# A change to a kernel

A Trainium2 kernel in raw Bass. Each change is traced through the code before it is run; then its result is given, and at the end why.

## The inputs

From the reference program:

~~~python
D_MODEL = 1024
BATCH = 1
SEQ = 256
DEPTH = 2
CTX_LEN = 256
GRID_W = 64
N_MIXERS = 2
N_HEADS = 8
HEAD_DIM = 64
V_DIM = 2 * HEAD_DIM
QK_WIDTH = N_HEADS * 2 * HEAD_DIM
V_WIDTH = N_HEADS * V_DIM
ROPE_THETA = 10000.0
ROPE_PAIRS = HEAD_DIM // 4
N_FOURIER_GROUPS = 4
FOURIER_GROUP = D_MODEL // N_FOURIER_GROUPS
D_FF = 2816
N_MOD = 9
Q_BLOCK = 128
EPS = 1e-6
N_ATTN_LAYERS = (DEPTH + N_MIXERS - 1) // N_MIXERS
N_FOURIER_LAYERS = DEPTH // N_MIXERS
DEPTH_2 = 1
CHUNK = 64
SB_BLOCK = 128
SB_HEADS = 8
SB_HEAD_DIM = 64
SB_WIDTH = SB_HEADS * SB_HEAD_DIM
RET_HEADS = 8
RET_QK_DIM = 64
RET_V_DIM = 128
RET_QK_WIDTH = RET_HEADS * RET_QK_DIM
RET_V_WIDTH = RET_HEADS * RET_V_DIM
IN_COLS = 3 * SB_WIDTH + 2 * RET_QK_WIDTH + 2 * RET_V_WIDTH
N_BRANCHES = 2
ROPE_BASE = 10000.0
N_GROUPS = 4
EXPERTS_PER_GROUP = 4
N_EXPERTS = N_GROUPS * EXPERTS_PER_GROUP
TOP_K_IN_GROUP = 2
D_FF_EXPERT = 512
_drawn_inputs = setup_inputs
def setup_inputs(seed=0):
    out = dict(first_inputs(seed))
    for name, value in second_inputs(seed + 1).items():
        if name != "x":
            out[name + "_2"] = value
    return out
def setup_inputs(seed=0):
    import zlib
    import numpy as np
    out = dict(_drawn_inputs(seed))
    spreads = {}
    factors = {'attn_q_g': 3.68,
     'attn_k_g': 4.026,
     'attn_lam_q1': 3.816,
     'attn_lam_k1': 5.071,
     'attn_lam_q2': 3.929,
     'attn_lam_k2': 8.0,
     'norm_mix_g_2': 2.679,
     'b_gate_2': 6.304,
     'ret_norm_g_2': 5.062,
     'norm_ffn_g_2': 3.184,
     'b_group_router_2': 4.149,
     'b_expert_router_2': 4.061,
     'norm_final_g_2': 2.841}
    for name, (base, spread) in spreads.items():
        noise = np.random.default_rng([zlib.crc32(name.encode()), seed]).standard_normal(out[name].shape)
        drawn = base * np.exp(spread * noise) if base else spread * noise
        out[name] = __import__('jax').numpy.asarray(drawn.astype(out[name].dtype))
    for name, factor in factors.items():
        out[name] = (out[name] * factor).astype(out[name].dtype)
    return out
~~~

## The kernel

This version passes the check below. Parts that the changes do not touch are left out, as marked.

~~~python
from contextlib import ExitStack
import numpy as np
import concourse.bass as bass
from concourse import mybir
F32 = mybir.dt.float32
F32R = mybir.dt.float32r
ALU = mybir.AluOpType
ACT = mybir.ActivationFunctionType
AX_X = mybir.AxisListType.X
P = 128
D = 1024
KD = D // P
# ... lines 13 to 19 left out
U = 4
# ... lines 21 to 23 left out
MOD_W = 256
MOD_UNITS = N_MOD * D // MOD_W
MOD_NEED = 2 * D // MOD_W
MOD_FIRST = 3 * D // MOD_W
MOD_BOTH = 2 * D // MOD_W
MOD_LATE = 8
MOD_JOBS = 2 * MOD_UNITS - MOD_FIRST + MOD_BOTH - MOD_LATE
# ... lines 31 to 51 left out
N_GROUPS = 4
IN_GROUP = 4
ONE_BLOCK = 2
QUARTERED = 1
STEPS = 6
WIDE_USERS = 8 * P + 6
EXP_FF = 512
BIG = 1e30
# ... lines 60 to 65 stand in the diff
HALF_UP = UP_SLABS // 2
SMALL = 4
THIRD = 5
ROOT_MEAN = 1.0 / 32
assert ROOT_MEAN ** 2 * D == 1.0
QUART = 6
QUARTER = P // 4
HALF = P // 2
XG_SLOTS = 3 * P
# ... lines 75 to 118 left out
CONST = {}
# ... lines 120 to 122 left out
    CONST[_name] = (_at, _n)
# ... lines 124 to 136 left out
def make_constants():
    c = np.zeros((P, N_CONST), np.float32)
    def put(name, a):
        at, n = CONST[name]
# ... lines 141 to 150 left out
    before = (i[:, None] < i[None, :]).astype(np.float32)
    put("keep", np.concatenate([before, np.ones((P, P)), before], 1))
    put("first", np.tile(np.array([4.0, 3.0, 2.0, 1.0]), (P, 1)))
# ... lines 154 to 242 left out
def build(nc, t, out):
    ph = phases()
# ... lines 245 to 248 left out
    with ExitStack() as ctx:
        place = [-(-nc.sbuf_base // TURN) * TURN]
        def sb(name, width, dt=F32, parts=P, at=None):
            where = place[0] if at is None else at
            if at is None:
                place[0] += 32 * -(-width // 8)
                assert place[0] <= 229344 - 32, (name, place[0])
            return nc.alloc_sbuf_tensor_at(name, [parts, width], dt, offset=where)
# ... lines 257 to 260 left out
        SLOT = KD * P
# ... lines 262 to 266 left out
        xs_at = place[0]
# ... lines 268 to 278 left out
        cst_at = place[0]
# ... lines 280 to 329 left out
        A = At(region)
# ... lines 331 to 354 left out
        A = At(region)
        A.at = modw_at
# ... lines 357 to 364 left out
        A = At(region)
# ... lines 366 to 378 left out
        router_at = A.at - 4 * (KD * 20) - 96
        yr = sb("yr", HEADS * SEQ, at=region)
        ret_sq = sb("ret_sq", HEADS * SEQ, at=sq_at)
        A = At(region)
        uhi = A("uhi", 2 * D, F32R)
        ulo = A("ulo", 2 * D, F32R)
        xghi = A("xghi", KD * XG_SLOTS, F32R)
        xglo = A("xglo", KD * XG_SLOTS, F32R)
        xg_small = A("xg_small", KD * P)
# ... lines 388 to 393 left out
        order = A("order", N_GROUPS * IN_GROUP + 1, mybir.dt.int32)
# ... lines 395 to 397 left out
        x_tok = sb("x_tok", 2 * D, at=sq_at)
        pmat = sb("pmat", 2 * SLOTS, F32R, at=rv_at)
        sg_small = sb("sg_small", SEQ, at=rv_at + 4 * (2 * SLOTS))
        hf_small = sb("hf_small", SEQ, at=rv_at + 4 * (2 * SLOTS + SEQ))
# ... lines 402 to 404 left out
        hf_third = sb("hf_third", SEQ, at=rv_at + 4 * (2 * SLOTS + 2 * SEQ))
        assert 2 * SLOTS + 3 * SEQ <= 2 * BOTH + 2 * BOTH and 5 * SEQ <= 2 * SLOTS
# ... lines 407 to 413 stand in the diff
            return ps[parts, 512 * b + first:512 * b + first + n]
        rope_table = cst[:, CONST["cosA"][0]:CONST["cosA"][0] + 2 * SEQ]
        modps = bank(7).rearrange("p (b c) -> p b c", c=2)
        landed = [sem(f"landed{u}") for u in range(U)]
# ... lines 418 to 424 left out
        mod_landed = [sem(f"mod_landed{s}") for s in range(U)]
# ... lines 426 to 447 left out
            return 32 + 16 * TILES * (n // TILES + 1)
        ret_shifted = in_x[0:2]
# ... lines 450 to 456 stand in the diff
        csil_ready = sem("csil_ready")
        eps_ready = sem("eps_ready")
# ... lines 459 to 463 left out
        moe_hi = sem("moe_hi")
        moe_lo = sem("moe_lo")
        moe_used = sem("moe_used")
# ... lines 467 to 481 left out
        def tn2(name, n=0):
            return tn(name, 2 * n).rearrange("p (h n) -> p h n", h=2)
# ... lines 484 to 497 left out
        def lanes(t):
            return 3 if t < IN_GROUP else 2
# ... lines 500 to 507 left out
        def wide_in(t):
            if t >= IN_GROUP:
                return (2, 3)
            return (0,) if t == ONE_BLOCK else (0, 1)
# ... lines 512 to 517 left out
        def silu_through(t, b):
            order = (0, SMALL, THIRD, 1) if t == 0 else blocks_in(t)
# ... lines 520 to 528 left out
        def up_pair(t, c):
            return up_at(t) + c
        def down_pair(t, c):
            return up_at(t + 1) + (UP_SLABS if t + 1 < STEPS else 0) + c
        def down_third(t, c):
            return up_at(t + 1) + (UP_SLABS if t + 1 < IN_GROUP else 0) + c
        def pair_slab(i, lane):
            j = (2 * i + lane) % RAWS
            return (raw if j < U else raw_more)[:, j % U * SLOT:(j % U + 1) * SLOT]
        def picked_slab(i, picked):
            j = 2 * i % RAWS
            return (raw if j < U else raw_more)[:, bass.ds(j % U * SLOT + picked, SLOT)]
# ... lines 541 to 549 stand in the diff
                SPLIT.append((b, i))
                USED[b, i] = len(USED) + 1
        def used_narrow(b, first):
            for i in range(first, first + HALF_UP):
                USED[b, i] = len(USED) + 1
        for t_ in range(STEPS + 1):
            for first in ((0, HALF_UP) if t_ < STEPS else ()):
                early = t_ == first == 0
                for c_ in range(HALF_UP if early else 0):
# ... lines 559 to 569 left out
        split_no = {x: q for q, x in enumerate(SPLIT)}
        THIRD_USED = {i: n for (b_, i), n in USED.items() if b_ in (THIRD, QUART)}
        def parts_through(q):
            return q + (3 if q else 2)
        def due(used):
            return next((q for q in range(RING, len(SPLIT)) if USED[SPLIT[q - RING]] >= used), len(SPLIT))
        def due_in(t, used):
            return min(due(used), split_no[wide_in(t + 1)[0], up_pair(t + 1, 0)] if t + 1 < STEPS else len(SPLIT))
        def written(t, b, c):
# ... lines 579 to 592 stand in the diff
        Y_ORDER = (0, 1, 2)
        PLACES = {0: 0, 1: 1, 2: 2, 3: 2}
        WEIGHTS = {0: 0, 1: 1, 2: 2, 3: 2, SMALL: 5, THIRD: 6, QUART: 7}
# ... lines 596 to 625 left out
        def turned_pair(q):
            return bank(4 + q % 2).rearrange("p (k h f) -> p k h f", k=2, h=2)
        def token_pair(x, q):
            return x[:, :].rearrange("p (h k f) -> p k h f", h=2, k=KD)[:, 2 * q:2 * q + 2]
# ... lines 630 to 632 left out
        def col(name, k=0):
            at = VEC[name] + k
            return cols[:, at:at + 1]
# ... lines 636 to 737 left out
        S = {}
# ... lines 739 to 776 left out
        def _(sp):
            def mod_unit(l, m, dst, landed_):
                sp.dma_start(dst.rearrange("p (k n) -> p k n", k=KD), k128(t["w_mod"][l])[:, :, bass.ds(m * MOD_W, MOD_W)]).then_inc(landed_, 16)
            def slab(r, u, nk, src, first=False):
                if not first:
                    sp.wait_ge(lo_ready, U * (r - 1) + u + 1)
                sp.dma_start(raw[:, u * SLOT:u * SLOT + nk * P].rearrange("p (k n) -> p k n", k=nk), src).then_inc(landed[u], 16)
# ... lines 784 to 810 left out
            def shifts_ret(name):
                def before(c):
# ... lines 813 to 827 left out
            def mod_load(r, u, lowest, jobs=range(MOD_JOBS)):
# ... lines 829 to 843 left out
                if job < 2 * MOD_BOTH + U:
                    if slot % 2:
                        sp.wait_ge(mod_rows, 5)
                    else:
                        sp.wait_ge(mod_jobs, 2 * MOD_BOTH - 2 + slot)
# ... lines 849 to 853 left out
            def late_units(js):
                for j in js:
                    if j == 0:
                        sp.wait_ge(slab_done, U * ph["l0f1.down2"][0])
                    if j == 4:
                        sp.wait_ge(mod_jobs, MOD_JOBS)
# ... lines 860 to 969 left out
            sp.wait_ge(slab_done, U * (ph["wout"][0] + 2))
            experts = {}
            def expert_at(t_, lane, ready):
                rank, p = rank_of(t_, lane), turn_of(t_, lane)
                p += N_GROUPS * rank + (1 if rank else 0)
                sp.wait_ge(S["rt_order"], ready)
                experts[t_, lane] = sp.value_load(order[0:1, p:p + 1], min_val=0, max_val=N_GROUPS * IN_GROUP - 1)
            def expert_rows(w, t_, lane):
                return w[0].rearrange("e (k p) n -> p e k n", p=P)[:, bass.ds(experts[t_, lane], 1)]
            def pair_load(i, lane, src):
                before = i - U
                if before >= 0:
                    splits = [split_no[b, before] for b in range(4) if (b, before) in split_no and (b in (1, lane) or b == 2 + lane)]
                    if splits:
                        sp.wait_ge(moe_lo, parts_through(max(splits)))
                    if lane and (SMALL, before) in USED:
# ... lines 986 to 995 stand in the diff
                if t_ == lane == 0 and c < 2:
                    for j, half_landed in enumerate((pair_landed(c, 0)[0], landed[0] if c else S["in_dft"])):
                        sp.dma_start(pair_slab(c, 0)[:, j * 512:(j + 1) * 512], w[:, :, 2 * c + j:2 * c + j + 1].rearrange("p a k n -> p (a k n)")).then_inc(half_landed, 16)
                    return
                src = w[:, :, 2 * (c % 4):2 * (c % 4) + 2].rearrange("p a k n -> p (a k) n")
                third_load(up_pair(t_, c), src) if lane == 2 else pair_load(up_pair(t_, c), lane, src)
            def down_load(t_, c, lane):
# ... lines 1003 to 1023 stand in the diff
            sp.wait_ge(S["fin_out"], 1)
            sp.dma_start(out[0, 0:P, :], out_t[:, 0:D]).then_inc(out_done, 16)
            sp.wait_ge(out_done, 32)
        @block.scalar
        def _(act):
            link_at = [0]
            def link(ins):
                link_at[0] += 1
                ins.then_inc(act_link, 1)
                act.wait_ge(act_link, link_at[0])
            def split_hi(r, u, nk, wait_done=True, at=0):
                act.wait_ge(landed[u], 16 * r + 16)
                if wait_done:
                    act.wait_ge(slab_done, U * (r - 1) + u + 1)
                nc.scalar.activation(hi[:, u * PITCH + at:u * PITCH + at + nk * P], raw[:, u * SLOT:u * SLOT + nk * P], ACT.Copy).then_inc(hi_ready, 1)
# ... lines 1039 to 1069 left out
            def mod_scale(r, u, lowest):
                if U * lowest < 2 * MOD_BOTH:
                    return
                act.wait_ge(mod_landed[u], 16 * r + 16 * (1 - 2 * MOD_BOTH // U + (0 if u % 2 else MOD_BOTH // 2)))
# ... lines 1074 to 1077 left out
            def row_copy(batch):
# ... lines 1079 to 1084 left out
                nc.scalar.activation(row_buffer(batch), bank(BATCH_BANK[batch], MOD_W), ACT.Copy).then_inc(mod_rows_copied, 1)
            def hidden_pair(r, p, T, j, split0, split1, part=None):
# ... lines 1087 to 1090 left out
                nc.scalar.activation(chunk(hhi, j, part=part or tok(T)), hf[:, p * BOTH:p * BOTH + T], ACT.Copy).then_inc(hhi_ready, 1)
                split1()
            def late_hi(late, k):
                s, gain, set_ = late
                if s == FOURIER_NORM:
                    nc.scalar.activation(chunk(nhi, k, part=X_COLS), chunk(xs, k, part=X_COLS), ACT.Copy, scale=gain(k)).then_inc(S["xf_ready"], 1)
# ... lines 1097 to 1099 left out
                nc.scalar.activation(chunk(nhi, k, part=X_COLS), chunk(xs, k, part=X_COLS), ACT.Copy, scale=gain(k)).then_inc(nhi_ready, 1)
            def hidden_pair_late(r, p, h, j, split0, split1):
# ... lines 1102 to 1105 left out
                nc.scalar.activation(chunk(hhi, j, part=H_COLS), hf[:, p * BOTH:p * BOTH + SEQ], ACT.Copy).then_inc(hhi_ready, 1)
                split1()
            def finish_hi(s, k):
# ... lines 1109 to 1112 left out
                nc.scalar.activation(fin_rest(k), out.bitcast(F32), ACT.Identity, scale=-1.0, bias=shift).then_inc(nhi_ready, 1)
# ... lines 1114 to 1232 left out
            def q_square(h):
# ... lines 1234 to 1241 left out
                nc.scalar.activation(q_pair(h)[:, 0:SEQ], bank(h % U, SEQ), ACT.Copy, scale=col("q_g")).then_inc(evacuated, 1)
# ... lines 1243 to 1245 left out
            def q_root():
                act.wait_ge(S["qk_var"], 4)
                nc.scalar.activation(tq[:, BOTH:BOTH + 4 * HEADS], tr[:, BOTH:BOTH + 4 * HEADS], ACT.Sqrt, scale=1.0 / 64).then_inc(S["qk_rstd"], 1)
# ... lines 1249 to 1256 left out
            def keep_v(c, half):
# ... lines 1258 to 1262 left out
                nc.scalar.activation(dst, bank(half).rearrange("p (t n) -> p t n", t=2), ACT.Copy).then_inc(evacuated, 1)
# ... lines 1264 to 1267 left out
            def exps(n):
# ... lines 1269 to 1271 left out
                for c in range(2):
                    ti = 2 * (n % 2) + c
                    nc.scalar.activation(ee[:, ti * BOTH:(ti + 1) * BOTH], bank(4 + ti), ACT.Exp, bias=mx[:, ti:ti + 1],
                                         scale=q_scale(n)[:, c:c + 1], accum_out=rsum[:, ti:ti + 1]).then_inc(S["exp_done"], 1)
            def turned_copy(n):
# ... lines 1277 to 1281 left out
                nc.scalar.activation(dst, bank(weight_bank(n)).rearrange("p (k n) -> p k n", k=4), ACT.Copy).then_inc(S["at_copied"], 1)
# ... lines 1283 to 1289 left out
            def o_hi(h):
                act.wait_ge(S["on_turned"], h + 1)
                nc.scalar.activation(chunk(nhi, h, part=slice(0, SEQ)), bank(TURN_BANK[h % TILES], SEQ), ACT.Copy, scale=gqk[:, 0:1]).then_inc(S["on_hi"], 1)
# ... lines 1293 to 1332 left out
            for g in range(FOURIER_GROUPS):
                act.wait_ge(S["y_done"], 2 * g + 1)
                nc.scalar.activation(spectrum(yt_hi, g, 0), bank(SPEC_BANK[g][0], SPEC_W), ACT.Copy, scale=rstd[:, 0:1]).then_inc(S["y_copied"], 1)
                act.wait_ge(S["y_done"], 2 * g + 2)
                nc.scalar.activation(spectrum(yt_hi, g, 1), bank(SPEC_BANK[g][1], SPEC_W), ACT.Copy, scale=rstd[:, 1:2]).then_inc(S["y_copied"], 1)
            def freq_hi(g, n):
                act.wait_ge(S["f_done"], n)
                nc.scalar.activation(frequencies(hhi, g), bank(FREQ_BANK[g], SEQ + 1), ACT.Copy).then_inc(S["f_hi"], 1)
                act.wait_ge(S["f_hi"], 2 * g + 1)
                nc.scalar.activation(chunk(hhi, FOURIER_GROUPS + g, part=H_COLS)[0:P - 1], turned_tokens(hhi, g), ACT.Copy).then_inc(S["f_hi"], 1)
# ... lines 1343 to 1345 left out
            nc.scalar.activation(edge_hi[:, :], bank(EDGE_BANK, SEQ, 0, slice(0, FOURIER_GROUPS)), ACT.Copy).then_inc(S["y_copied"], 1)
# ... lines 1347 to 1352 left out
            def rows_hi(k):
                act.wait_ge(nt_ready, scaled_before(6) + k + 1)
                nc.scalar.activation(chunk(nhi, k, part=slice(0, SEQ)), nt[:, (k % 2) * BOTH:(k % 2) * BOTH + SEQ], ACT.Copy).then_inc(nhi_ready, 1)
# ... lines 1356 to 1358 left out
            def beside(T):
                for c in range(4):
                    if T == SBO_AT[c]:
                        act.wait_ge(S["sbo_done"], c + 1)
                        nc.scalar.activation(chunk(nhi, c, part=X_COLS), bank(6, SEQ), ACT.Copy).then_inc(S["sb_hi"], 1)
# ... lines 1364 to 1398 left out
            def ret_hi(h):
                act.wait_ge(S["mix_full"], h + 1)
                nc.scalar.activation(chunk(nhi, h, part=X_COLS), yr[:, h * SEQ:(h + 1) * SEQ], ACT.Copy).then_inc(S["ro_hi"], 1)
# ... lines 1402 to 1405 left out
            def mix_hi(c):
                act.wait_ge(S["gate_raw"], c + 1)
                nc.scalar.activation(chunk(nhi, c, part=slice(0, SEQ)), gates[:, c * SEQ:(c + 1) * SEQ], ACT.Copy).then_inc(S["mix_hi"], 1)
# ... lines 1409 to 1411 left out
            for q in range(4):
# ... lines 1413 to 1416 left out
                nc.scalar.activation(token_pair(uhi, q), turned_pair(q), ACT.Copy).then_inc(S["xt_hi"], 1)
            act.wait_ge(var_ready, 15)
            act.wait_ge(S["xt_sq"], 8)
            for h in range(2):
                root = nc.scalar.activation(tn("inv", 2)[:, h:h + 1], tn("ss", 8)[:, 6 + h:7 + h], ACT.Sqrt, bias=tn("mean", 2)[:, h:h + 1], scale=1.0 / D)
# ... lines 1422 to 1426 left out
            def gather_hi(k, first):
                act.wait_ge(S["g_ps"], (0 if first else KD) + k + 1)
# ... lines 1429 to 1436 stand in the diff
                    act.wait_ge(S["m_hidden"], blocks_before(t_))
                else:
                    act.wait_ge(S["ws_ready"], 2 if b > 3 else 1)
                at = 5 * WEIGHTS[b] + 4
                nc.scalar.activation(sg_of(b), gate_of(b), ACT.Silu, scale=wslot[:, at:at + 1]).then_inc(S["m_silu"], 1)
            def hidden_hi(t_, b):
                act.wait_ge(S["m_turned"], blocks_through(t_, third_in(t_) if b > 3 else b))
                turned = turned_of(b).rearrange("p (q n) -> p q n", q=4) if b == QUART else turned_of(b)
                nc.scalar.activation(mh_of(0, t_, b), turned, ACT.Copy).then_inc(S["mh_hi_done"], 1)
            def half_slab_hi(i, j):
                act.wait_ge(pair_landed(i, 0)[0], 48)
                if j:
                    act.wait_ge(landed[0], 16 * (ph["wout"][0] + 3)) if i else act.wait_ge(S["in_dft"], 64)
                at = slice(j * 512, (j + 1) * 512)
                nc.scalar.activation(ring(True, i)[:, at], pair_slab(i, 0)[:, at], ACT.Copy).then_inc(moe_hi, 1)
            def moe_split_hi(q, picked):
                b, i = SPLIT[q]
                for lane in ((0, 1) if b == 1 else (b // 3,)):
                    act.wait_ge(*pair_landed(i, lane))
                if q >= RING:
                    act.wait_ge(moe_used, USED[SPLIT[q - RING]])
                src = picked_slab(i, picked) if b == 1 else pair_slab(i, b // 3)
                nc.scalar.activation(ring(True, q), src, ACT.Copy).then_inc(moe_hi, 1)
            def y_hi(b):
                act.wait_ge(moe_used, USED[b, down_pair(IN_GROUP - 1, DOWN_SLABS - 1)])
                for n in range(2):
                    at = side(b) * D + n * 512
                    nc.scalar.activation(uhi[:, at:at + 512], bank(Y_BANK[b] + n), ACT.Copy).then_inc(S["yo_hi"], 1)
            act.wait_ge(S["rt_order"], 1)
            picked = act.value_load(order[0:1, 4:5], min_val=0, max_val=SLOT)
# ... lines 1467 to 1469 left out
            for i in range(1, 4):
                gather_hi(2 * i, True)
                gather_hi(2 * i + 1, True)
                if i == 1:
                    for j in range(2):
# ... lines 1475 to 1480 stand in the diff
            nc.scalar.activation(tn("e2", 2), tn("d", 2), ACT.Exp).then_inc(S["rt_e2"], 1)
            def moe_step(q):
# ... lines 1483 to 1485 left out
                for t_ in range(STEPS):
                    for b in blocks_in(t_):
                        if q == due_in(t_, written(t_, b, HALF_UP - 1)):
# ... lines 1489 to 1500 left out
            for n in range(2):
                act.wait_ge(moe_used, USED[2, down_pair(STEPS - 1, DOWN_SLABS - 1)] - 1 + n)
                nc.scalar.activation(uhi[:, n * 512:(n + 1) * 512], bank(Y_BANK[2] + n), ACT.Copy).then_inc(S["yo_hi"], 1)
# ... lines 1504 to 1512 left out
            nc.scalar.activation(out_t[:, D:2 * D], out_t[:, D:2 * D], ACT.Copy, scale=tn("rstd", 2)[:, 1:2]).then_inc(rstd_ready, 1)
# ... lines 1514 to 1516 left out
        def _(dve):
            link_at = [0]
            def link(ins):
                link_at[0] += 1
                ins.then_inc(dve_link, 1)
                dve.wait_ge(dve_link, link_at[0])
            v = nc.vector
            def split_lo(r, u, nk, at=0):
                dve.wait_ge(hi_ready, U * r + u + 1)
                s = slice(u * PITCH + at, u * PITCH + at + nk * P)
                v.tensor_tensor(lo[:, s], raw[:, u * SLOT:u * SLOT + nk * P], hi[:, s].bitcast(F32), ALU.subtract).then_inc(lo_ready, 1)
# ... lines 1528 to 1594 left out
            def mod_job(r, u):
# ... lines 1596 to 1598 left out
                if U * r < 2 * MOD_BOTH:
# ... lines 1600 to 1602 left out
                    dve.wait_ge(mod_landed[2 * p], 16 * r + 16)
# ... lines 1604 to 1622 left out
                dve.wait_ge(mod_scaled, job + (1 - 2 * MOD_BOTH))
# ... lines 1624 to 1627 left out
                dve.wait_ge(mod_link, rest * job + (rest + 2 * MOD_BOTH * (KD - 1 - rest)))
# ... lines 1629 to 1904 left out
            def keep_k(u, h):
                v.tensor_scalar(qk[:, h * QKW + SEQ:(h + 1) * QKW], bank(u), col("k_g"), None, ALU.mult).then_inc(S["k_copied"], 1)
# ... lines 1907 to 1913 left out
                link(v.tensor_tensor(kx, kx, const("cosA"), ALU.mult))
# ... lines 1915 to 2164 left out
            def ret_scale(h):
                y = yr[:, h * SEQ:(h + 1) * SEQ]
                dve.wait_ge(S["ro_spread"], h + 1)
                v.scalar_tensor_tensor(out=y, in0=y, scalar=col("ret_norm", h), in1=bank(4 + h % 4, SEQ), op0=ALU.mult, op1=ALU.mult).then_inc(S["ro_scaled"], 1)
# ... lines 2169 to 2208 left out
            g3 = cols[:, VEC["norm_ffn"]:VEC["norm_ffn"] + KD].unsqueeze(2).to_broadcast([P, KD, 20])
            v.tensor_tensor(w3, w3, g3, ALU.mult).then_inc(S["router_scaled"], 1)
            plain("retout", gated(KD), first=mix)
# ... lines 2212 to 2218 stand in the diff
                link(v.reduce_sum(tn("mean", 2), tn("ss", 8)[:, 0:6].rearrange("p (q h) -> p h q", h=2), AX_X))
                v.tensor_scalar(tn("mean", 2), tn("mean", 2), 1.0 / D, EPS, ALU.mult, ALU.add).then_inc(var_ready, 1)
            def pair_rows(c):
# ... lines 2222 to 2225 left out
            plain("wout", add_to_x(SEQ, lambda c: [1.0]), side=pair_rows)
# ... lines 2227 to 2280 left out
            v.scalar_tensor_tensor(out=key, in0=counts, scalar=8.0, in1=const("first"), op0=ALU.mult, op1=ALU.add)
# ... lines 2282 to 2296 left out
            v.tensor_copy(order[:, 0:5], tn("now", 5)).then_inc(S["rt_order"], 1)
# ... lines 2298 to 2318 left out
            def place_tokens(a, b, slot="slot"):
                for h in range(2):
                    v.tensor_scalar(pmat[:, h * SLOTS + a:h * SLOTS + b], slot_row("iota")[:, a:b], tn(slot)[:, h:h + 1], None,
                                    ALU.is_equal).then_inc(S["rt_place"], 1)
# ... lines 2323 to 2333 left out
            v.tensor_copy(order[:, 5:17], sg_small[:, 220:232]).then_inc(S["rt_order"], 1)
            def gather_lo(k, first):
                dve.wait_ge(S["g_hi"], (0 if first else KD) + k + 1)
# ... lines 2337 to 2343 stand in the diff
                dve.wait_ge(moe_hi, parts_through(q))
                src = picked_slab(i, picked) if b == 1 else pair_slab(i, b // 3)
                v.tensor_tensor(ring(False, q), src, ring(True, q).bitcast(F32), ALU.subtract).then_inc(moe_lo, 1)
            for i in range(4):
                for j in range(2):
                    gather_lo(2 * i + j, True)
                    if i == 0:
                        dve.wait_ge(moe_hi, j + 1)
# ... lines 2352 to 2355 left out
                if i == 1:
                    for j in range(2):
                        dve.wait_ge(moe_hi, 3 + j)
# ... lines 2359 to 2368 stand in the diff
            turned_by = sg_small[:, 0:32].rearrange("p (h j g) -> p h j g", h=2, j=4)
            chosen_rank, shifted = tn2("chosen_rank", 4), tn2("shifted", 4)
# ... lines 2371 to 2397 left out
            w5 = tn2("w5", 5)
            dve.wait_ge(S["rt_exp"], 2)
            dve.wait_ge(S["rt_e2"], 2)
            v.tensor_tensor(in_turn[:, 1], in_turn[:, 1], tn2("e2", 1).to_broadcast([P, 2, 4]), ALU.mult)
            link(v.scalar_tensor_tensor(out=tn("den", 2), in0=tn("e2", 2), scalar=1.0, in1=tn("sum", 2), op0=ALU.add, op1=ALU.mult))
            v.tensor_tensor(in_turn[:, 0], in_turn[:, 0], in_turn[:, 1], ALU.add)
            v.tensor_copy(w5[:, :, 4:5], tn2("rstd", 1))
            link(v.reciprocal(tn("g1", 2), tn("den", 2)))
            v.tensor_tensor(w5[:, :, 0:4], in_turn[:, 0], tn2("g1", 1).to_broadcast([P, 2, 4]), ALU.mult).then_inc(S["rt_weights"], 1)
# ... lines 2407 to 2413 stand in the diff
                own = tn("own_turns", 4)
                dve.wait_ge(S["ws_ready"], 1)
# ... lines 2416 to 2419 left out
                link(v.tensor_scalar(own, slot_row("four"), float(ONE_BLOCK), None, ALU.is_equal))
# ... lines 2421 to 2426 left out
                ins.then_inc(S["ws_ready"], 1)
            def unused_places():
                v.memset(mh_third[:, QUARTERED % 2 * SEQ:(QUARTERED % 2 + 1) * SEQ].rearrange("p (q n) -> p q n", q=4)[:, :, QUARTER:HALF], 0.0).then_inc(S["ws_ready"], 1)
            def hidden(t_, b):
                dve.wait_ge(moe_used, written(t_, b, UP_SLABS - 1))
# ... lines 2432 to 2444 left out
            def small_add(t_):
                dve.wait_ge(moe_used, USED[SMALL, down_pair(t_, DOWN_SLABS - 1)])
# ... lines 2447 to 2451 left out
            def third_add(t_):
                dve.wait_ge(moe_used, THIRD_USED[down_third(t_, DOWN_SLABS - 1)])
# ... lines 2454 to 2458 left out
            def x_add(h):
                dve.wait_ge(S["sc_done"], h + 1)
                x = x_tok[:, h * D:(h + 1) * D]
                v.tensor_tensor(x, x, ps[:, (4 + 2 * h) * 512:(6 + 2 * h) * 512], ALU.add).then_inc(S["x_added"], 1)
            def moe_step(q):
# ... lines 2464 to 2471 stand in the diff
                    for b in blocks_in(t_):
                        if q == due_in(t_, written(t_, b, UP_SLABS - 1)):
                            if t_ == 0 and b == SMALL:
# ... lines 2475 to 2481 stand in the diff
                    if t_ < IN_GROUP and q == due(THIRD_USED[down_third(t_, DOWN_SLABS - 1)]):
                        third_add(t_)
                for b in (0, 1):
                    if q == due(USED[b, down_pair(IN_GROUP - 1, DOWN_SLABS - 1)]):
                        y_lo(b)
                for h in range(2):
                    if q == due(USED[3, up_pair(STEPS - 1, (HALF_UP - 1, HALF_UP + 1)[h])] + 1):
# ... lines 2489 to 2494 left out
            def gain_row(n):
                at = slice(D + n * 512, D + (n + 1) * 512)
                v.tensor_tensor(out_t[:, at], x_tok[:, at], gfin[:, n * 512:(n + 1) * 512], ALU.mult).then_inc(S["x_added"], 1)
# ... lines 2498 to 2519 left out
        def _(pe):
# ... lines 2521 to 3141 left out
            def chunk_rows(k):
                if k == 0:
                    pe.wait_ge(S["router_scaled"], 1)
                pe.wait_ge(evacuated, U * ph["wout"][0] + k + 1)
                q = k // 2
                if k % 2 == 0 and q >= 2:
                    pe.wait_ge(S["xt_lo"], q - 1)
# ... lines 3149 to 3157 left out
            plain("wout", part=slice(0, SEQ), chunk_ready=lambda k: pe.wait_ge(S["mix_lo"], k + 1),
# ... lines 3159 to 3166 left out
            before, ones = const("keep", P), const("ones")
            pe.matmul(bank(1, 20), ones, sel[:, 0:20], start=True, stop=False)
            pe.matmul(bank(1, 20), ones, sel[:, 20:40], start=False, stop=True).then_inc(S["rt_counts"], 1)
            pe.matmul(bank(0, 40), before, sel, start=True, stop=False)
            pe.matmul(bank(0, 20, 20), ones, sel[:, 0:20], start=False, stop=True).then_inc(S["rt_counts"], 1)
# ... lines 3172 to 3178 stand in the diff
                    pe.wait_ge(S["g_lo"], max(KD + k - 3, KD))
                elif k >= 4:
                    pe.wait_ge(S["g_lo"], k - 3)
                for j, u in enumerate((uhi, ulo)):
                    for h in range(2):
                        ins = pe.matmul(o, u[:, h * D + k * P:h * D + (k + 1) * P], pmat[:, h * SLOTS + n0:h * SLOTS + n0 + n],
                                        start=(j == h == 0), stop=(j == h == 1))
# ... lines 3186 to 3192 stand in the diff
                ins.then_inc(S["sm_ps"], 1)
            def slab_split(b, i):
                q = split_no[b, i]
# ... lines 3196 to 3205 left out
            def up_first(c):
                h_, l_ = ring(True, c), ring(False, c)
                for j in range(2):
                    o, xh, xl, w, first, last = up_operands(0, c, j)
                    pe.wait_ge(moe_hi, 2 * c + j + 1)
                    pe.wait_ge(S["g_lo"], 2 * c + j + 1)
# ... lines 3212 to 3215 left out
                ins.then_inc(moe_used, 1)
            def up_wide(t_, c, b):
# ... lines 3218 to 3228 left out
                ins.then_inc(moe_used, 1)
            def up_narrow(t_, c, b):
# ... lines 3231 to 3250 left out
                ins.then_inc(moe_used, 1)
            def down_wide(t_, c, b):
# ... lines 3253 to 3260 left out
                ins.then_inc(moe_used, 1)
            def down_narrow(t_, c, b):
# ... lines 3263 to 3271 left out
                if b == QUART:
                    pe.wait_ge(S["ws_ready"], 3)
# ... lines 3274 to 3278 left out
                ins.then_inc(moe_used, 1)
# ... lines 3280 to 3289 left out
            def scatter_large(h):
                if h == 0:
                    pe.wait_ge(S["yo_lo"], 4)
                    pe.wait_ge(S["ys_added"], added(IN_GROUP - 1, THIRD))
# ... lines 3294 to 3299 left out
                ins.then_inc(S["sc_done"], 1)
            def slot_weight_sums(b):
# ... lines 3302 to 3308 stand in the diff
            pe.wait_ge(S["rt_place"], 2)
            for k in range(4):
                gather(k, True)
            pe.wait_ge(S["xt_lo"], 3)
            for c in range(4):
                if c:
                    pe.wait_ge(S["g_lo"], 2 * c + 2)
                up_first(c) if c < 2 else up_wide(0, c, 0)
# ... lines 3317 to 3335 stand in the diff
                for first in ((0, HALF_UP) if t_ else (HALF_UP,)):
                    for b in narrow_in(t_):
                        if t_ == 1 and first == 0 and b != SMALL:
                            for x in wide_in(0):
                                turn_hidden(0, x)
                        for c in range(first, first + HALF_UP):
                            up_narrow(t_, c, b)
# ... lines 3343 to 3349 stand in the diff
                            scatter_large((c - HALF_UP + 1) // 2)
                if t_ == 0:
                    continue
                if t_ == STEPS - 1:
                    pe.wait_ge(S["x_added"], 2)
                for b in narrow_in(t_ - 1):
                    if b != SMALL:
                        for x in wide_in(t_):
# ... lines 3358 to 3366 left out
            pe.wait_ge(S["mh_hi_done"], blocks_before(STEPS))
            pe.wait_ge(S["mh_lo_done"], lows_before(STEPS))
            for c in range(DOWN_SLABS):
                down_wide(STEPS - 1, c, 3)
            for n in range(2):
# ... lines 3372 to 3378 left out
                ins.then_inc(moe_used, DOWN_SLABS - 1 if n == 0 else 1)
# ... lines 3380 to 3406 left out
~~~

## The check

Each version is built for the chip and then run in the instruction-level simulator with its race detector on. The run must end, and the outputs must be finite and agree with the reference within bounds. A version can fail by a data race, a semaphore race, a deadlock, NaN or inf, wrong values, a read of memory that it has not written, or a refusal by the build. The simulator fills memory that was never written with NaN and refuses most reads of bytes that still belong to an earlier tile.

## Change 1, to the kernel above

~~~diff
--- before.py
+++ after.py
@@ -60,6 +60,8 @@
 SLOTS = 5 * P
 SLOTS_FIRST = 2 * P
 RAWS = 8
+SPARE = 3
+THIRD_RING = U + SPARE
 RING = 6
 UP_SLABS = 8
 DOWN_SLABS = 4
@@ -407,7 +409,10 @@
         y_small = sb("y_small", 512, at=cst_at + 4 * CONST["blk64"][0])
         mh_hi = sb("mh_hi", 2 * 1024, F32R, at=xs_at)
         mh_lo = sb("mh_lo", 2 * 1024, F32R, at=xs_at + 4 * 2 * 1024)
+        raw_early = sb("raw_early", 4 * SLOT, at=xs_at)
         raw_third = sb("raw_third", 4 * SLOT, at=region)
+        raw_spare = [sb(f"raw_spare{n}", SLOT, at=at) for n, at in enumerate((cst_at + 4 * CONST["cosA"][0], A.at, A.at + 4 * SLOT))]
+        assert A.at + 8 * SLOT <= router_at
         raw_more = sb("raw_more", U * SLOT, at=nhi_at)
         ps = ctx.enter_context(nc.psum_tensor("ps", [P, 8 * 512], F32))
         def bank(b, n=512, first=0, parts=slice(0, P)):
@@ -450,7 +455,6 @@
         def times_ret_shifted(j):
             return times_shifted(2 * HEADS - 1) + 2 * 16 * TILES * (j // 2 + 1)
         x_squared = sem("x_squared")
-        third_landed = landed
         in_vec = sem("in_vec")
         in_const = sem("in_const")
         cols_ready = sem("cols_ready")
@@ -541,9 +545,16 @@
         def pair_landed(i, lane):
             return slot_landed[(2 * i + lane) % RAWS], 16 * (2 * i // RAWS + 3)
         def third_slab(i):
-            return raw_third[:, i % U * SLOT:(i % U + 1) * SLOT]
+            if i < U:
+                return raw_early[:, i * SLOT:(i + 1) * SLOT]
+            j = (i - U) % THIRD_RING
+            return raw_third[:, (j - SPARE) * SLOT:(j - SPARE + 1) * SLOT] if j >= SPARE else raw_spare[j][:, :]
         def third_at(i):
-            return third_landed[i % U], 16 * (ph["wout"][0] + 2 + i // U + 1 + (0 if i % U else 1))
+            u, before = i % (2 * U), i // (2 * U)
+            if u < U:
+                return landed[u], 16 * (ph["wout"][0] + 2 + before + 1 + (0 if u else 1))
+            u -= U
+            return mod_landed[u], 16 * ((MOD_JOBS - 1 - u) // U + 1 - 2 * MOD_BOTH // U + (0 if u % 2 else MOD_BOTH // 2) + before + 1)
         SPLIT, USED = [], {}
         def used_wide(bs, i):
             for b in bs:
@@ -579,14 +590,18 @@
             return USED[third_in(t) if b > 3 else b, up_pair(t, c)]
         def added(t, b):
             return 2 * t + (1 if b == SMALL else 2)
+        def narrow_turn(t):
+            return HALF_UP + (1 if t == ONE_BLOCK else 0)
         def turned_at(t, b):
             if b >= SMALL:
-                return USED[wide_in(t)[-1], up_pair(t, HALF_UP)] + 1
+                return USED[wide_in(t)[-1], up_pair(t, narrow_turn(t))] + 1
             if t == STEPS - 1:
                 return USED[3, down_pair(t - 1, 0)] + 1
             return USED[SMALL, down_pair(t - 1, DOWN_SLABS - 1) if t else up_pair(1, HALF_UP - 1)] + 1
         def first_bank(k):
             return (6, 7, 2, 3)[k % 4]
+        def second_bank(k):
+            return (7, 2, 4, 5)[k % 4]
         GATE_BANK = {0: 0, 1: 1, 2: 0, 3: 1}
         UP_BANK = {0: 0, 1: 1, 2: 0, 3: 1}
         Y_BANK = {0: 4, 1: 6, 2: 4, 3: 4, SMALL: 2, THIRD: 3}
@@ -986,10 +1001,12 @@
                         sp.wait_ge(moe_used, USED[SMALL, before])
                 sp.dma_start(pair_slab(i, lane), src).then_inc(pair_landed(i, lane)[0], 16)
             def third_load(i, src):
-                if i < U:
+                if i == 0:
+                    sp.wait_ge(moe_hi, 4)
+                if i == U + SPARE:
                     sp.wait_ge(S["g_ps"], 2 * KD)
-                else:
-                    sp.wait_ge(moe_used, THIRD_USED[i - U])
+                if i >= 2 * U:
+                    sp.wait_ge(moe_used, THIRD_USED[i - (THIRD_RING if i >= U + THIRD_RING else 2 * U)])
                 sp.dma_start(third_slab(i), src).then_inc(third_at(i)[0], 16)
             def up_load(t_, c, lane):
                 w = expert_rows(t["w_exp_gate_2"] if c < 4 else t["w_exp_up_2"], t_, lane)
@@ -1003,21 +1020,36 @@
                 src = expert_rows(t["w_exp_down_2"], t_, lane)[:, :, c].rearrange("p a n -> p (a n)")
                 third_load(down_third(t_, c), src) if lane == 2 else pair_load(down_pair(t_, c), lane, src)
             TOGETHER = ((0, 0), (0, 1), (1, 0), (1, 1), (0, 2), (1, 2), (2, 0), (2, 1), (2, 2), (3, 2), (3, 1), (3, 0))
-            for lane in range(3):
+            thirds = [(t_ - d, c, d) for t_ in range(IN_GROUP + 1) for d in range(2) if 0 <= t_ - d < IN_GROUP for c in range(DOWN_SLABS if d else UP_SLABS)]
+            def next_thirds(n):
+                for t_, c, down in thirds[:n]:
+                    if c == down == 0:
+                        expert_at(t_, 2, 2)
+                    (down_load if down else up_load)(t_, c, 2)
+                del thirds[:n]
+            for lane in range(2):
                 expert_at(0, lane, 2 if lane else 1)
                 for c in range(HALF_UP):
                     up_load(0, c, lane)
-            for t_ in range(STEPS):
-                for first in ((0, HALF_UP) if t_ else (HALF_UP,)):
+            next_thirds(HALF_UP + SPARE + 2)
+            for lane in (1, 0):
+                for c in range(HALF_UP, UP_SLABS):
+                    up_load(0, c, lane)
+            next_thirds(2)
+            for t_ in range(1, STEPS):
+                for first in (0, HALF_UP):
                     for c, lane in TOGETHER:
-                        if lane < lanes(t_):
+                        if lane < 2:
                             if c == first == 0:
                                 expert_at(t_, lane, 2)
                             up_load(t_, first + c, lane)
-                if 0 < t_:
-                    for c, lane in TOGETHER:
-                        if lane < lanes(t_ - 1):
-                            down_load(t_ - 1, c, lane)
+                        elif t_ < IN_GROUP:
+                            next_thirds(1)
+                for c, lane in TOGETHER:
+                    if lane < 2:
+                        down_load(t_ - 1, c, lane)
+                    elif t_ <= IN_GROUP:
+                        next_thirds(1)
             for lane in (1, 0):
                 for c in range(DOWN_SLABS):
                     down_load(STEPS - 1, c, lane)
@@ -1429,8 +1461,8 @@
                 at = k * XG_SLOTS + (0 if first else SLOTS_FIRST)
                 n = SEQ if first else P
                 if not first:
-                    nc.scalar.activation(xg_small[:, k * P:(k + 1) * P], bank(4 + k % 4, P, P), ACT.Copy, scale=col("norm_ffn", k))
-                nc.scalar.activation(xghi[:, at:at + n], bank(first_bank(k) if first else 4 + k % 4, n), ACT.Copy, scale=col("norm_ffn", k)).then_inc(S["g_hi"], 1)
+                    nc.scalar.activation(xg_small[:, k * P:(k + 1) * P], bank(second_bank(k), P, P), ACT.Copy, scale=col("norm_ffn", k))
+                nc.scalar.activation(xghi[:, at:at + n], bank(first_bank(k) if first else second_bank(k), n), ACT.Copy, scale=col("norm_ffn", k)).then_inc(S["g_hi"], 1)
             def silu(t_, b):
                 act.wait_ge(moe_used, written(t_, b, HALF_UP - 1))
                 if t_:
@@ -1475,6 +1507,9 @@
                         half_slab_hi(1, j)
                 else:
                     moe_split_hi(i, None)
+                if i == 2:
+                    act.wait_ge(S["xt_lo"], 4)
+                    nc.scalar.activation(token_pair(x_tok, 3), turned_pair(3), ACT.Copy).then_inc(S["xt_hi"], 1)
             act.wait_ge(S["sm_ps"], 1)
             nc.scalar.activation(smat[:, :], ps[:, 4 * 512:4 * 512 + 5 * SEQ], ACT.Copy).then_inc(S["sm_done"], 1)
             act.wait_ge(S["rt_e2"], 1)
@@ -2212,7 +2247,8 @@
             mix_lo(KD - 1)
             def pair_lo(q):
                 dve.wait_ge(S["xt_hi"], q + 1)
-                v.tensor_copy(token_pair(x_tok, q), turned_pair(q))
+                if q < 3:
+                    v.tensor_copy(token_pair(x_tok, q), turned_pair(q))
                 v.tensor_tensor(token_pair(ulo, q), turned_pair(q), token_pair(uhi, q).bitcast(F32), ALU.subtract).then_inc(S["xt_lo"], 1)
             def early_mean():
                 dve.wait_ge(S["xt_sq"], 6)
@@ -2337,7 +2373,7 @@
                 at = k * XG_SLOTS + (0 if first else SLOTS_FIRST)
                 n = SEQ if first else P
                 at = slice(at, at + n)
-                v.scalar_tensor_tensor(out=xglo[:, at], in0=bank(first_bank(k) if first else 4 + k % 4, n), scalar=col("norm_ffn", k), in1=xghi[:, at].bitcast(F32),
+                v.scalar_tensor_tensor(out=xglo[:, at], in0=bank(first_bank(k) if first else second_bank(k), n), scalar=col("norm_ffn", k), in1=xghi[:, at].bitcast(F32),
                                        op0=ALU.mult, op1=ALU.subtract).then_inc(S["g_lo"], 1)
             def moe_split_lo(q, picked):
                 b, i = SPLIT[q]
@@ -2359,10 +2395,9 @@
                         at = slice(j * 512, (j + 1) * 512)
                         v.tensor_tensor(ring(False, 1)[:, at], pair_slab(1, 0)[:, at], ring(True, 1)[:, at].bitcast(F32), ALU.subtract).then_inc(moe_lo, 1)
                     pair_lo(3)
-                if i == 2:
-                    place_tokens(SLOTS_FIRST, SLOTS)
-                    dve.wait_ge(S["rt_order"], 1)
-                    picked = dve.value_load(order[0:1, 4:5], min_val=0, max_val=SLOT)
+            place_tokens(SLOTS_FIRST, SLOTS)
+            dve.wait_ge(S["rt_order"], 1)
+            picked = dve.value_load(order[0:1, 4:5], min_val=0, max_val=SLOT)
             def by_group(x):
                 return x.rearrange("p h (g j) -> p h j g", g=4)
             spread, placed = (sg_small[:, at:at + 32].rearrange("p (h j g) -> p h j g", h=2, j=4) for at in (64, 96))
@@ -2407,7 +2442,7 @@
             def slot_weights():
                 w = wslot[:, 0:25].rearrange("p (b n) -> p b n", n=5)
                 dve.wait_ge(S["ws_ps"], 1)
-                link(v.tensor_copy(w, bank(3, 25).rearrange("p (b n) -> p b n", n=5)))
+                link(v.tensor_copy(w, bank(1, 25).rearrange("p (b n) -> p b n", n=5)))
                 v.tensor_tensor(w[:, :, 0:4], w[:, :, 0:4], w[:, :, 4:5].to_broadcast([P, 5, 4]), ALU.mult).then_inc(S["ws_ready"], 1)
             def small_weights():
                 low, high, first, then = slice(0, HALF), slice(HALF, P), slice(15, 20), slice(20, 25)
@@ -2464,8 +2499,7 @@
                 if q == U:
                     for k in range(KD):
                         gather_lo(k, False)
-                        if k == 5:
-                            slot_weights()
+                    slot_weights()
                 if q == U + 1:
                     small_weights()
                 for t_ in range(STEPS):
@@ -2475,7 +2509,7 @@
                                 unused_places()
                             hidden(t_, b)
                     for b in wide_in(t_):
-                        if q == due(turned_at(t_, b)):
+                        if q == due(turned_at(t_, b)) - (0 if t_ else 3):
                             hidden_lo(t_, b)
                     if t_ < IN_GROUP and q == due(USED[SMALL, down_pair(t_, DOWN_SLABS - 1)]):
                         small_add(t_)
@@ -3172,7 +3206,7 @@
             idle(8, 2)
             def gather(k, first):
                 n0, n = (0, SLOTS_FIRST) if first else (SLOTS_FIRST, SEQ)
-                o = bank(first_bank(k) if first else 4 + k % 4, n)
+                o = bank(first_bank(k) if first else second_bank(k), n)
                 if first:
                     pe.wait_ge(S["xt_lo"], k // 2 + 1)
                 if not first:
@@ -3186,7 +3220,8 @@
                 ins.then_inc(S["g_ps"], 1)
             def turn_places():
                 pe.wait_ge(S["rt_place"], 4)
-                pe.wait_ge(S["g_lo"], KD - 1)
+                pe.wait_ge(S["xt_hi"], 5)
+                pe.wait_ge(S["g_lo"], KD)
                 for b in range(5):
                     for h in range(2):
                         ins = pe.transpose(ps[:, 4 * 512 + b * SEQ + h * P:4 * 512 + b * SEQ + (h + 1) * P], pmat[:, h * SLOTS + b * P:h * SLOTS + (b + 1) * P].bitcast(F32), const("ident"))
@@ -3302,7 +3337,7 @@
                 if b == 0:
                     pe.wait_ge(S["rt_weights"], 1)
                 for h in range(2):
-                    ins = pe.matmul(bank(3, 5, 5 * b), pmat[:, h * SLOTS + b * P:h * SLOTS + (b + 1) * P].bitcast(F32), tn2("w5", 5)[:, h],
+                    ins = pe.matmul(bank(1, 5, 5 * b), pmat[:, h * SLOTS + b * P:h * SLOTS + (b + 1) * P].bitcast(F32), tn2("w5", 5)[:, h],
                                     start=(h == 0), stop=(h == 1))
                 if b == 4:
                     ins.then_inc(S["ws_ps"], 1)
@@ -3317,19 +3352,19 @@
                 if c < 2:
                     gather(2 * c + 4, True)
                     gather(2 * c + 5, True)
-                if c == 2:
-                    turn_places()
-            pe.wait_ge(S["sm_done"], 1)
+            turn_places()
             for k in range(KD):
+                if k == 2:
+                    pe.wait_ge(S["sm_done"], 1)
                 gather(k, False)
-                if 1 <= k < 6:
-                    slot_weight_sums(k - 1)
-            pe.wait_ge(S["ws_ready"], 1)
+                if k >= 3:
+                    slot_weight_sums(k - 3)
             for b in narrow_in(0):
                 for c in range(HALF_UP):
                     if b == SMALL:
                         pe.wait_ge(S["g_lo"], KD + 2 * c + 2)
                     up_narrow(0, c, b)
+            pe.wait_ge(S["ws_ready"], 1)
             for c in range(HALF_UP):
                 up_wide(0, c, 1)
             for t_ in range(STEPS):
@@ -3343,7 +3378,7 @@
                     for c in range(first, first + HALF_UP):
                         for b in wide_in(t_):
                             up_wide(t_, c, b)
-                        if c == HALF_UP:
+                        if c == narrow_turn(t_):
                             for x in narrow_in(t_):
                                 turn_hidden(t_, x)
                         if t_ == STEPS - 1 and c in (HALF_UP - 1, HALF_UP + 1):
~~~

### Trace

1. Hunks in diff order.
- Constants SPARE=3, THIRD_RING=7.
- SBUF: `raw_early` at xs_at; `raw_spare` at cosA, A.at and A.at+4096 bytes.
- `third_slab`/`third_at`: four early slabs, then a ring of seven; semaphores alternate between `landed` and `mod_landed`.
- `narrow_turn`: moves step 2's narrow turn by one slab. `second_bank`: 7,2,4,5.
- SP: new waits in `third_load`; the `thirds` list; new load order.
- ACT: second-gather banks; copy of turned pair 3 into `x_tok` with a fifth `xt_hi`.
- DVE: that copy removed; `place_tokens` after the loop; slot weights read from bank 1, after all `gather_lo`; `hidden_lo` three splits earlier at t=0.
- PE: banks; waits in `turn_places`; slot sums in bank 1; later `turn_places`, `sm_done` and `ws_ready` waits; narrow turn.

2. Ring geometry. i=0..3 use raw_early. i=4,5,6 use spares 0,1,2; i=7..10 use raw_third 0..3; i=11 returns to spare 0. For i=8,9,10 the wait is `THIRD_USED[i-8]`; for i≥11 it is `THIRD_USED[i-7]`. i=11 waits for slab 4, the slab it replaces. i=8..10 enter unused slots, so only their semaphores need protection: i=8 shares landed[0] with i=0 and waits for its consumer. i=11 shares landed[3] with i=3, consumed before slab 4. Slot and semaphore reuse agree.

3. Do the counts agree? For u<4, i=0 needs landed[0] at 16*(wout+4), one past the second-half load that `half_slab_hi(1,1)` awaits at wout+3. i=8 needs one more. For mod_landed, MOD_JOBS=72-12+8-8=60, so the last round is 14 for each u. The value before thirds is 15-4+4=15 increments for even u and 11 for odd, the same formula as `mod_scale`. i=4 waits for 16, i=5 for 12. The late units' semaphore is in left-out lines, so whether they add to mod_landed is open.

4. Is raw_early free? It spans 4*1024*4=16384 bytes, the same as mh_hi plus mh_lo. i=0 waits `moe_hi, 4`. ACT gives that after its gathers 2 and 3, which need g_ps 4; the PE issued its token transposes of xs before these gathers, and the Trainium skill on TensorE says matmuls complete in program order. On the other side, mh is written only after turns that the PE does after THIRD's first four slabs. `t_ == 1 and first == 0 and b != SMALL` places the wide turn later still. Closed on both sides by printed lines.

5. raw_third against uhi/ulo: both span 16384 bytes at region. i=7 is the first slab there and waits `S["g_ps"], 2 * KD`, after the last reader among the gathers. At the end, i=44..47 fall on j=5,6,0,1: raw_third 2 and 3, then spares 0 and 1. Only two of the last four slabs now overlap the Y staging, fewer than before. The 4096 bytes at cosA cover 1024 columns; the rope table names 512 of them and the rest of the CONST layout is left out. The A.at pair is bounded by the new assert.

6. SP order. `next_thirds(9)` gives i=0..8. i=7 waits for the second gather, i=8 for THIRD slab 0. Does the PE need pairs 4..7 to get there? It needs wide block 0 slabs 0..3, gathers, SMALL 0..3 and THIRD 0; all use pairs 0..3 or thirds already issued. ACT and DVE at q=4 gather before block 1's splits of pairs 0..3. Then lane 1 pairs 4..7 wait up to split 7 (moe_lo 10) and SMALL's use 8. Splits 6 and 7 need moe_used of splits 0 and 1. No pair above 3 is involved. No cycle.

7. Later trips: `next_thirds(2)` gives i=9,10. In t=1, the first lane-2 entry loads i=11 and waits `THIRD_USED[4]`; the old entry loaded i=8 and waited for the same slab. The three-slab lead cancels against ring 7 versus 4 in every later entry. Total: 11+12+12+12=47, and t=4 takes the last of 48; `thirds[:n]` on an empty list does nothing. Register loads come at c=down=0, ahead of each expert's use. The list order is t=1 up 8..15, t=0 down 16..19, t=2 up 20 onward, matching `down_third`.

8. hidden_lo at due-3. Block 0 and 1 at t=0 make splits 0..15. `turned_at(0,b)` is first reached by split 16, so due is 22 and DVE now stops at 19. Does the turn need split 19? The PE needs splits up to 15 and SMALL's pairs 8..11. Loading pair 11 needs pair 7's split 15, moe_lo 18. `hidden(0,b)` is capped at q=16. If ACT waits until 22 for hidden_hi, its splits 19..21 use pairs 9 and 10 and need splits 13..15 consumed. All are available, so DVE is released. SP's pair 13 needs moe_lo 22, and pair 13 is not needed for the turn. Closed.

9. narrow_turn at t=2 is 5. The PE issues the turn after c=5; `turned_at` names that slab's use plus one, the next slab. Both sides use one function, and later wide slabs do not need the narrow result.

10. Turned pair 3 lies in bank 5. DVE subtracts, xt_lo 4; ACT waits 4, copies, xt_hi 5. DVE reaches pair_lo(3) after moe_hi 4, which ACT gives before i=2, so neither blocks the other. `turn_places` waits xt_hi 5 before writing banks 4, 5 and half of 6. ACT and DVE reads of bank 5 are serial. DVE's later `x_add` waits sc_done, behind this PE wait, so ACT's x_tok write is ordered. The g_lo 8 wait clears bank 6.

11. Second gather: k=0 bank 7, k=1 bank 2, both free at g_lo 8. k=2,3 use banks 4,5 after sm_done; k=4 waits g_lo 9, k=7 waits 12, each releasing its own bank. `ps` writes are fp32. ACT and DVE follow each other through g_hi.

12. Slot sums at k=3..7 go to bank 1, whose earlier counts are old. `rt_weights` needs sm results and ACT's exps, not the second gather's completion, so waiting at k=3 does not cycle. DVE copies bank 1 and raises ws_ready before the PE's `up_wide(0, c, 1)`. Bank order holds. Each sum closes before the next starts, so first_mm clearing loses no partial sum, as the Trainium skill describes for PSUM.

13. Narrow matmuls now start before ws_ready. Could SMALL use bank 2? Its c=0 waits only g_lo 10, while gather 5 in bank 2 is read at g_lo 14. That would be a clobber. SMALL's gate bank is in left-out lines; if it is bank 3, now vacated by the slot sums, the move is sound. THIRD starts after g_lo 16, so any gather bank is safe for it.

14. Weighing: no printed line shows a fault. The waits of the ring, SP order and early hidden_lo all close. Left open are the narrow bank, the constants after cosA and the late-unit semaphore. The riskiest new access is the DMA into raw_early over xs, closed by `sp.wait_ge(moe_hi, 4)`. The forecast is a pass, with a race as the main alternative.

Verdict before the run: it passes the check (chance of passing: 73 in 100).

### Result

The version passed the check. It also gave the right result on a Trainium2 chip.

## Why change 1 passed

A near version failed with a data race:

~~~text
PsumBankConflict: PSUM bank conflict (core 0): Activation READ(ps) and the earlier DVE READ(ps) both use PSUM bank 5, partitions 0-31, and nothing orders them: the earlier instruction is DVE instruction #1738 and engine Activation is only synchronized with DVE instructions through #1733.
Prior Instruction I-9492 : DVE TensorTensor wait:S[xt_hi]>=4 out=[dt.float32r@ulo_146_set+768:[[2048, 128], [128, 2], [1024, 2], [1, 128]]] in=[dt.float32@ps_set+2560:[[4096, 128], [1, 512]], dt.float32@uhi_145_set+768:[[2048, 128], [128, 2], [1024, 2], [1, 128]]] op=AluOpType.subtract  update:S[xt_lo]++1
[cut]
~~~

From that version to this one:

~~~diff
--- before.py
+++ after.py
@@ -1509,4 +1509,5 @@
                     moe_split_hi(i, None)
                 if i == 2:
+                    act.wait_ge(S["xt_lo"], 4)
                     nc.scalar.activation(token_pair(x_tok, 3), turned_pair(3), ACT.Copy).then_inc(S["xt_hi"], 1)
             act.wait_ge(S["sm_ps"], 1)
~~~

The easiest place to break was PSUM bank 5, where token pair 3 lies: `turned_pair(q)` is `bank(4 + q % 2)`. The change moves the plain copy of that pair into `x_tok` from DVE to ACT, while DVE still reads the bank for `ulo`.

`act.wait_ge(S["xt_lo"], 4)` keeps them apart. The fourth `xt_lo` comes from DVE's own subtract of pair 3, so ACT reads only after DVE has finished. PE then waits `pe.wait_ge(S["xt_hi"], 5)` before its transposes overwrite the bank.

The near version lacks only this wait. Its message shows DVE instruction #1738, I-9492, a subtract waiting `xt_hi` 4 and reading `ps_set+2560`, which is 5 * 512, against an ACT read of bank 5. DVE was known to ACT only through #1733. The ACT instruction is cut from the message, but the one line that differs stands directly before the `x_tok` copy, which reads bank 5.

The rule comes from the message and from the Trainium skill's PSUM page, which agree: two engines on one bank and quadrant collide, reads against reads included. The near version was not run on a chip.

The other risk, ring reuse, holds because i=11 waits for slab 4, the slab in its slot, and i=8 waits for slab 0, which shares its semaphore.

The trace in hindsight. The forecast was right. Step 10 decided it: it found both reads of bank 5 and the order xt_lo 4, then xt_hi 5. Step 14 ranked the DMA into raw_early as riskiest; the near version shows that the bank 5 wait was also essential.



Steps 3, 5 and 13 rested on left-out lines: late-unit increments, constants after cosA, and the narrow bank. Step 4 relied on unprinted users of xs, step 8 on ACT's unprinted due point, and step 12 on the unprinted path to `rt_weights`. The pass settles these for the check, including the narrow bank against gather 5; the chip run gave right values.

To carry over. When a change moves one of two PSUM reads to another engine, check for a wait that orders the two engines' reads of that bank, whichever comes first, and that the next writer waits for the last reader.
